# A change to a kernel

A Trainium2 kernel in raw Bass. Each change is traced through the code before it is run; then its result is given, and at the end why.

## The inputs

From the reference program:

~~~python
D_MODEL = 1024
BATCH = 1
SEQ = 1024
DEPTH = 2
DEC_BATCH = 1
DEC_SEQ = 512
PAST_LEN = 128
GRID_W = 64
NA_HEADS = 8
NA_HEAD_DIM = 64
NA_WIN_ROWS = 8
NA_WIN_COLS = 16
NA_W = NA_HEADS * NA_HEAD_DIM
CONV_CH = 512
CONV_WIDTH = 31
MLA_HEADS = 8
MLA_NOPE = 64
MLA_ROPE = 32
MLA_V = 64
Q_LORA = 256
KV_LORA = 128
ROPE_THETA = 10000.0
ATTN_BLOCK = 128
MLA_W = MLA_HEADS * MLA_V
FNET_GROUPS = 4
FNET_GROUP_DIM = 128
FNET_W = FNET_GROUPS * FNET_GROUP_DIM
PLE_DIM = 256
EPS = 1e-6
N_EVEN = (DEPTH + 1) // 2
N_ODD = DEPTH // 2
EVEN_SPLITS = (NA_W, NA_W, NA_W, NA_W, CONV_CH, CONV_CH, CONV_CH)
ODD_SPLITS = (Q_LORA, KV_LORA, MLA_ROPE, MLA_W, FNET_W, FNET_W)
EVEN_IN = sum(EVEN_SPLITS)
ODD_IN = sum(ODD_SPLITS)
kernel_name = "hybrid_natten_conformer_mla_fnet_encoder"
_drawn_inputs = setup_inputs
def setup_inputs(seed: int = 0) -> dict:
    key = jax.random.key(seed)
    ks = jax.random.split(key, 24)
    f32 = jnp.float32
    def nrm(k, shape, fan_in):
        return jax.random.normal(k, shape, f32) * (fan_in ** -0.5)
    def gain(k, shape):
        return 1.0 + 0.02 * jax.random.normal(k, shape, f32)
    return {
        "x_prompt": jax.random.normal(ks[0], (BATCH, SEQ, D_MODEL), f32),
        "x_sample": jax.random.normal(ks[1], (DEC_BATCH, DEC_SEQ, D_MODEL), f32),
        "p_prompt": jax.random.normal(ks[2], (DEPTH, BATCH, SEQ, PLE_DIM), f32),
        "p_sample": jax.random.normal(ks[3], (DEPTH, DEC_BATCH, DEC_SEQ, PLE_DIM), f32),
        "g_pre": gain(ks[4], (DEPTH, D_MODEL)),
        "g_post": gain(ks[5], (DEPTH, D_MODEL)),
        "w_ple": nrm(ks[6], (DEPTH, PLE_DIM, D_MODEL), PLE_DIM),
        "w_ple_gate": nrm(ks[7], (DEPTH, D_MODEL, D_MODEL), D_MODEL),
        "w_in_e": nrm(ks[8], (N_EVEN, D_MODEL, EVEN_IN), D_MODEL),
        "rpb": 0.1 * jax.random.normal(ks[9], (N_EVEN, NA_HEADS, 2 * NA_WIN_ROWS - 1, 2 * NA_WIN_COLS - 1), f32),
        "dw_w": nrm(ks[10], (N_EVEN, CONV_WIDTH, CONV_CH), CONV_WIDTH),
        "dw_b": 0.02 * jax.random.normal(ks[11], (N_EVEN, CONV_CH), f32),
        "cln_g": gain(ks[12], (N_EVEN, CONV_CH)),
        "cln_b": 0.02 * jax.random.normal(ks[13], (N_EVEN, CONV_CH), f32),
        "w_out_e": nrm(ks[14], (N_EVEN, NA_W + CONV_CH, D_MODEL), NA_W + CONV_CH),
        "w_in_o": nrm(ks[15], (N_ODD, D_MODEL, ODD_IN), D_MODEL),
        "q_norm_g": gain(ks[16], (N_ODD, Q_LORA)),
        "kv_norm_g": gain(ks[17], (N_ODD, KV_LORA)),
        "w_uq": nrm(ks[18], (N_ODD, Q_LORA, MLA_HEADS * (MLA_NOPE + MLA_ROPE)), Q_LORA),
        "w_ukv": nrm(ks[19], (N_ODD, KV_LORA, MLA_HEADS * (MLA_NOPE + MLA_V)), KV_LORA),
        "w_out_o": nrm(ks[20], (N_ODD, MLA_W + FNET_W, D_MODEL), MLA_W + FNET_W),
    }
def setup_inputs(seed=0):
    import zlib
    import numpy as np
    out = dict(_drawn_inputs(seed))
    spreads = {}
    factors = {'g_post': 2.951,
     'rpb': 3.265,
     'cln_g': 3.467,
     'cln_b': 3.714,
     'q_norm_g': 8.0,
     'kv_norm_g': 8.0}
    for name, (base, spread) in spreads.items():
        noise = np.random.default_rng([zlib.crc32(name.encode()), seed]).standard_normal(out[name].shape)
        drawn = base * np.exp(spread * noise) if base else spread * noise
        out[name] = __import__('jax').numpy.asarray(drawn.astype(out[name].dtype))
    for name, factor in factors.items():
        out[name] = (out[name] * factor).astype(out[name].dtype)
    return out
~~~

## The kernel

This version passes the check below. Parts that the changes do not touch are left out, as marked.

~~~python
import math
from contextlib import ExitStack
import concourse.bass as bass
from concourse import mybir
import numpy as np
F32 = mybir.dt.float32
F32R = mybir.dt.float32r
ALU = mybir.AluOpType
ACT = mybir.ActivationFunctionType
AX = mybir.AxisListType
P = 128
D = 1024
# ... lines 13 to 17 left out
HALF = 512
# ... lines 19 to 21 left out
PLE = 256
# ... lines 23 to 27 left out
PAIRCOLS = KC * HALF
QCOLS = PAIRCOLS // 4
# ... lines 30 to 37 left out
THREE = ((0, 0), (0, 1), (1, 0))
class Ctx:
# ... lines 40 to 54 left out
    def sem(self, name):
        s = self.nc.alloc_semaphore(name=name)
        self.sems.append(s)
        return s
    def dram(self):
# ... lines 60 to 69 left out
        self.x2 = d("x2", TOK, D)
# ... lines 71 to 74 left out
        self.qs = d("mla_q", HEADS, P, TOK)
        self.kn = d("mla_kn", HEADS, DH, TOK)
# ... lines 77 to 88 stand in the diff
PLE_AT = 214720
SUMS_AT = 229056
class Region:
    def __init__(self, nc, start):
        self.nc, self.at = nc, start
    def sb(self, name, shape, dt=F32):
        off = -(-self.at // 32) * 32
        self.at = off + 4 * math.prod(shape[1:])
        return self.nc.alloc_sbuf_tensor_at(name, list(shape), dt, offset=off)
def tiles_of(ap, t):
    return ap[t * P:(t + 1) * P, :]
def load_quarter(g, sp, n):
    pair = max(i for i in range(len(PAIRS)) if QBASE[i] <= n)
    off = (n - QBASE[pair]) * QCOLS
    if n >= 2:
        sp.wait_ge(g.w_ready, n - 1)
    src = odd_quarter(g, n) if PAIRS[pair][:2] == "o7" else g.wall[WALL.index(PAIRS[pair]), :, off:off + QCOLS]
    sp.dma_start(g.raw[:, n % 2, :], src).then_inc(g.raw_loaded[n % 2], 16)
def split_quarter(g, pool, n):
    pair = max(i for i in range(len(PAIRS)) if QBASE[i] <= n)
    off = (n - QBASE[pair]) * QCOLS
    hi = g.W[0][:, pair % 2, off:off + QCOLS]
    lo = g.W[1][:, pair % 2, off:off + QCOLS]
    raw = g.raw[:, n % 2, :]
    pool.wait_ge(g.raw_loaded[n % 2], 16 * (n // 2 + 1))
    pool.tensor_tensor(hi, raw, g.zero[:, 0:1].broadcast_to([P, QCOLS]), ALU.add).then_inc(g.w_hi, 1)
    pool.wait_ge(g.w_hi, n + 1)
    pool.tensor_tensor(lo, raw, hi.bitcast(F32), ALU.subtract).then_inc(g.w_ready, 1)
def high_quarter(g, act, n):
    pair = max(i for i in range(len(PAIRS)) if QBASE[i] <= n)
    off = (n - QBASE[pair]) * QCOLS
    act.wait_ge(g.raw_loaded[n % 2], 16 * (n // 2 + 1))
    act.copy(g.W[0][:, pair % 2, off:off + QCOLS], g.raw[:, n % 2, :]).then_inc(g.w_hi, 1)
def low_quarter(g, pool, n):
    pair = max(i for i in range(len(PAIRS)) if QBASE[i] <= n)
    off = (n - QBASE[pair]) * QCOLS
    pool.wait_ge(g.w_hi, n + 1)
    pool.tensor_tensor(g.W[1][:, pair % 2, off:off + QCOLS], g.raw[:, n % 2, :],
                       g.W[0][:, pair % 2, off:off + QCOLS].bitcast(F32), ALU.subtract).then_inc(g.w_ready, 1)
# ... lines 128 to 137 left out
def rms_scale(pool, g, ss, n, done, base):
    w = ss.shape[-1]
    pool.tensor_scalar(ss, ss, 1.0 / n, EPS, ALU.mult, ALU.add).then_inc(done, 1)
# ... lines 141 to 146 left out
def project(g, pe, name, fm, order, psum, unit0, free, done, banks=8, width=HALF, step=None):
    for j in range(12):
# ... lines 149 to 151 left out
        for k in range(KC):
# ... lines 153 to 155 left out
            for a, m in THREE:
                if fm:
                    c, b = order[j]
                    mm = pe.matmul(psum[:, u % banks], w_at(g, name, a, k * HALF + c * P, P),
                                   g.XT[m][:, k, b * 512:(b + 1) * 512], start=i == 0, stop=i == 3 * KC - 1)
                else:
                    mm = pe.matmul(psum[:, u % banks, 0:width], g.XT[a][:, k, j * P:(j + 1) * P],
# ... lines 163 to 168 left out
def in_even(g, na, os):
    nc = g.nc
    names = ["u0", "u1", "q", "v", "k", "ga", "gb"]
    sb = g.region(g.after_rows).sb
    stage = sb("ie_stage", [P, 4, HALF])
    stage_hi = sb("ie_stage_hi", [P, 4, HALF], F32R)
    th = sb("ie_tanh", [P, 2, HALF])
# ... lines 176 to 182 left out
    yb = [stage_hi[:, 2].bitcast(F32), stage_hi[:, 3].bitcast(F32), sb("ie_y", [P, HALF])[:]]
    gpre, ss = sb("ie_gpre", [P, KC]), sb("ie_ss", [P, NT])
    first_x = g.region(g.after_rows).sb("ie_x", [P, 4, D])
    x_at = lambda t: first_x[:, t] if t < 4 else g.W_flat[t // 4 - 1][:, 1, t % 4 * D:(t % 4 + 1) * D]
# ... lines 187 to 193 stand in the diff
    for v in range(KC, 3 * KC):
        GROUP_AT.setdefault((2 + (v - KC) // 4, 1 + (v - KC) // 2 % 2 * KC // 2), []).append(v)
# ... lines 196 to 200 left out
    banks = st.enter_context(nc.psum_tensor("ie_ps", [P, 8, HALF], F32))
    ps, ps_n = banks[:, 0:6], banks[:, 6:8]
    ps_c = [banks[:, 5:7].rearrange("p a c -> p (a c)"), banks[:, 7]]
# ... lines 204 to 207 left out
    stored = [g.sem(f"ie_stored{i}") for i in range(4)]
# ... lines 209 to 224 left out
    for kd in kinds:
        by_act.append(by_act[-1] + (kd in ("tanh_u", "copy", "v")))
        by_dve.append(by_dve[-1] + (kd not in ("tanh_u", "v")))
        slot.append(sum(x in ("copy", "gate") for x in kinds[:len(slot)]) if kd in ("copy", "gate") else None)
# ... lines 229 to 235 stand in the diff
    cc, s, rest = 0, 0, 0
    for u, kd in enumerate(kinds):
        for _ in range(3 if kd in ("tanh_u", "v") else 2):
# ... lines 239 to 251 left out
    g.in_even_stored = [(stored[i], lo_out(i, U)) for i in range(4)]
# ... lines 253 to 278 left out
    def _(sp):
# ... lines 280 to 283 left out
        def load_conv(t):
            if t >= 2:
                sp.wait_ge(conv_t, t - 1)
            sp.dma_start(cin[:, t % 2].rearrange("p (c t) -> p c t", c=4),
# ... lines 288 to 293 stand in the diff
                sp.dma_start(g.ident[:], g.c_ident).then_inc(ident_in, 16)
                sp.dma_start(gpre[:], g.g_pre_cols).then_inc(gpre_in, 16)
        for n in range(4):
            sp.dma_start(first_raw(n), g.wall[0, :, n * QCOLS:(n + 1) * QCOLS]).then_inc(w_in[n], 16)
# ... lines 298 to 303 stand in the diff
            for q in range(4):
                if i + 1 < PIDX["out0_a"] and ((0, 2, 4, 6) if i == 0 else (0, 0, 2, 3))[q] == j:
                    os.wait_stored(sp, sum(x < u for x in SUM_LOADS))
# ... lines 307 to 314 left out
            if kd in ("copy", "gate"):
# ... lines 316 to 319 left out
                sp.dma_start(dest(u, 1), stage[:, slot[u] % 4]).then_inc(stored[slot[u] % 4], 16)
# ... lines 321 to 329 left out
            if u == Y0 - 4:
                sp.wait_ge(conv_stored, 16 * 8)
                for i in range(4):
                    sp.wait_ge(hi_stored[i], hi_out(i, U))
                    sp.wait_ge(stored[i], lo_out(i, 60))
# ... lines 335 to 341 left out
    first = lambda part, n: w_at(g, names[0], part, n * QCOLS, QCOLS)
    @g.cur.gpsimd
    def _(pool):
        def mix(j):
# ... lines 346 to 349 left out
            pool.tensor_tensor(at, at, yb[j % 3], ALU.mult).then_inc(mixed, 1)
# ... lines 351 to 359 left out
        for i in range(2):
            pool.sem_inc(g.raw_loaded[i], 32)
# ... lines 362 to 364 left out
        for n in range(4):
            pool.wait_ge(g.w_hi, n + 1)
            pool.tensor_tensor(first(1, n), first_raw(n), first(0, n).bitcast(F32), ALU.subtract).then_inc(g.w_ready, 1)
# ... lines 368 to 387 left out
    def _(act):
# ... lines 389 to 406 left out
        act.activation(x_at(3), x_at(3), ACT.Copy, scale=ss[:, 3:4]).then_inc(last_scaled, 1)
# ... lines 408 to 413 left out
        for u, kd in enumerate(kinds):
# ... lines 415 to 428 left out
                for j in range(2):
                    na.exponents(act, j)
# ... lines 431 to 436 stand in the diff
                w.then_inc(tanhed if kd == "gate" else ev_act, 1)
                if Y0 <= u < Y0 + NT:
# ... lines 439 to 442 left out
                    act.activation(thy, yb[t % 3], ACT.Tanh, scale=2.0).then_inc(y_tanhed, 1)
# ... lines 444 to 451 left out
    def _(dve):
        def scale_rows(b):
            for t in range(4 * b, 4 * b + (4 if b else 3)):
                dve.wait_ge(scaling, 2 * (b + 2) if b else 2 * (t // 2 + 1))
                dve.tensor_scalar(x_at(t), x_at(t), ss[:, t:t + 1], None, ALU.mult).then_inc(scaled, 1)
        def rows_low(v):
            k, b = GROUPS[v]
# ... lines 459 to 466 stand in the diff
        scale_rows(1)
        dve.wait_ge(g.w_ready, 4)
        for p0, p1 in PADS:
            dve.memset(ubuf[:, :, p0:p1], 0.0).then_inc(padded, 1)
        def u_unit(u):
# ... lines 472 to 477 left out
            dve.scalar_tensor_tensor(ubuf[:, cc, UOFF[b]:UOFF[b] + 512], th[:, i % 2], 1.0, ps[:, u % UB],
                                     ALU.add, ALU.mult).then_inc(ev_dve, 1)
        def gate_unit(u):
# ... lines 481 to 483 left out
            if s >= 4:
                dve.wait_ge(stored[s % 4], 16 * (s // 4))
            dve.scalar_tensor_tensor(stage[:, s % 4], th[:, i % 2], 1.0, ps[:, u % UB],
                                     ALU.add, ALU.mult).then_inc(ev_dve, 1)
        def conv_step(cc, s):
# ... lines 489 to 494 left out
            for i in range(2):
# ... lines 496 to 498 left out
                if s == 0:
                    dve.tensor_scalar(out, ubuf[:, cc, at], wconv[:, cc, 0:1], None, ALU.mult).then_inc(taps, 1)
                elif s < TAPS:
                    dve.scalar_tensor_tensor(out, ubuf[:, cc, at.start + s:at.stop + s], wconv[:, cc, s:s + 1], out,
                                             ALU.mult, ALU.add).then_inc(taps, 1)
                else:
                    dve.tensor_scalar(ubuf[:, cc, at], out, 0.5, wconv[:, cc, TAPS:TAPS + 1], ALU.mult, ALU.add).then_inc(taps, 1)
        def low_unit(u):
            sl, n = slot[u] % 4, names[u // 12]
            dve.wait_ge(ev_act, by_act[u + 1])
            if slot[u] >= 4:
                dve.wait_ge(stored[sl], 16 * (slot[u] // 4))
# ... lines 511 to 513 left out
            for at in parts:
                low = dve.scalar_tensor_tensor(dst[at], src[at], SCALE[n], high[at], ALU.mult, ALU.subtract)
            low.then_inc(ev_dve, 1)
        def finish(t):
            y = yb[t % 3]
            dve.wait_ge(y_tanhed, t + 1)
            dve.scalar_tensor_tensor(y, thy, 1.0, y, ALU.add, ALU.mult).then_inc(urow, 1)
        def normalised(t):
            y = yb[t % 3]
            dve.wait_ge(conv_t, t + 1)
            dve.bn_stats(bn[:, t % 2], ps_n[:, t % 2]).then_inc(stats, 1)
# ... lines 525 to 530 stand in the diff
            if t:
                finish(t - 1)
            dve.wait_ge(pooled, 2 * (t + 1))
            if t >= 3:
                dve.wait_ge(mixed, t - 2)
            dve.tensor_scalar(y, ps_n[:, t % 2], mv[:, t % 2, 0:1], mv[:, t % 2, 1:2], ALU.subtract, ALU.mult).then_inc(yrow, 1)
            dve.wait_ge(yrow, 3 * t + 1)
            dve.tensor_tensor(y, y, cln[:, 0], ALU.mult).then_inc(yrow, 1)
            dve.wait_ge(yrow, 3 * t + 2)
            dve.tensor_tensor(y, y, cln[:, 1], ALU.add).then_inc(yrow, 1)
        for u, kd in enumerate(kinds):
# ... lines 542 to 554 left out
            elif kd == "gate":
                if u == U - 1:
                    for j in range(na.FIRST):
                        na.minimum(dve, banks[:, j % 2], j)
# ... lines 559 to 564 left out
    def _(pe):
# ... lines 566 to 572 left out
        def turn_group(v, tiles=range(4)):
            k, b = GROUPS[v]
            pe.wait_ge(scaled, 4 * b + min(tiles[-1] + 1, 3))
            if tiles[-1] == 3:
                pe.wait_ge(last_scaled, 1)
# ... lines 578 to 588 left out
        def before(pe, u):
            if Y0 <= u < Y0 + NT:
                conv_rows(u - Y0)
            if u == U - 1:
# ... lines 593 to 602 stand in the diff
                turn_group(v, tiles)
        for i, n in enumerate(names):
# ... lines 605 to 607 left out
        na.products(pe, banks[:, 0], 2)
    st.close()
NG = NT // 2
class Pipeline:
# ... lines 612 to 618 left out
    def give(self, eng, *names):
        for n in names:
            if self.CREDIT[n]:
                eng.sem_inc(self[n], self.CREDIT[n])
# ... lines 623 to 634 left out
def attention_tail(g, pl, ps_pv, ps_back, pv_sb, sums, rinv, fold, fold_in):
# ... lines 636 to 648 left out
    def dve_norm(dve, h6, q, dst):
        pl.wait(dve, "back", h6 + q + 1)
        pl.wait(dve, "inverted", h6 + q + 1)
        dve.tensor_tensor(dst, ps_back[:, 0:P].rearrange("p (a d) -> p a d", a=2),
                          rinv[:, q % 2].rearrange("p (a o) -> p a o", o=1).broadcast_to([P, 2, DH]),
                          ALU.mult).then_inc(pl["normed"], 1)
# ... lines 655 to 676 left out
        sem = lambda n: g.sem("na_" + n)
# ... lines 678 to 733 left out
def natten(g, even, rows, os):
    nc = g.nc
    with ExitStack() as st:
        region = g.region(g.base)
        sb = lambda name, shape, dt=F32: region.sb("na_" + name, shape, dt)
# ... lines 739 to 755 left out
        sem = lambda n: g.sem("na_" + n)
# ... lines 757 to 771 left out
        def _(sp):
# ... lines 773 to 797 left out
            for h in range(HEADS):
# ... lines 799 to 808 left out
                if h == HEADS - 2:
                    os.wait_stored(sp, os.EARLY)
# ... lines 811 to 819 left out
        def _(pool):
# ... lines 821 to 827 left out
            def split_v(h):
# ... lines 829 to 838 left out
                for i, (b0, b1) in enumerate(((4, 6), (0, 4))):
# ... lines 840 to 843 left out
                    pool.tensor_tensor(part[:, :, :, DH:P], rows(raw)[:, :, b0:b1], part[:, :, :, 0:DH].bitcast(F32),
                                       ALU.subtract).then_inc(vsplit, 1)
# ... lines 846 to 986 left out
        region = g.region(OP_ROWS)
        self.inb = region.sb(f"op{l}_in", [P, 2, 4, HALF])
        self.end = region.at
        before = len(g.sems)
        sem = lambda n: g.sem(f"op{l}_{n}")
# ... lines 992 to 1028 left out
class Ple:
# ... lines 1030 to 1032 left out
        at = g.region(g.after_rows).sb
        self.p = [at(pre + "p_hi", [P, 2, PLE], F32R), at(pre + "p_lo", [P, 2, PLE], F32R)]
        at = g.region(OP_ROWS + 28672).sb
        second = [at(pre + "w_ple_hi1", [P, 2 * HALF], F32R), at(pre + "w_ple_lo1", [P, 2 * HALF], F32R)]
        at = g.region(PLE_AT).sb
# ... lines 1038 to 1041 left out
        sem = lambda n: g.sem(pre + n)
        self.w_in, self.w_split = sem("pw_in"), sem("pw_split")
        self.p_in, self.p_split, self.mm = [sem("pp_in0"), sem("pp_in1")], sem("pp_split"), sem("ple_mm")
# ... lines 1045 to 1058 left out
    def split_rows(self, pool, u):
# ... lines 1060 to 1063 left out
        pool.tensor_tensor(hi, self.p_raw[:, u % 2], self.g.zero[:, 0:1].broadcast_to([P, PLE]), ALU.add).then_inc(self.p_split, 1)
        pool.wait_ge(self.p_split, 2 * u + 1)
        pool.tensor_tensor(lo, self.p_raw[:, u % 2], hi.bitcast(F32), ALU.subtract).then_inc(self.p_split, 1)
# ... lines 1067 to 1069 left out
def out_proj(g, l, rows, ple):
# ... lines 1071 to 1073 left out
    with ExitStack() as st:
        inb, rows_in, side_in, hi, lo = rows.inb, rows.rows_in, rows.side_in, rows.hi, rows.lo
        mix = g.region(rows.end).sb(pre + "mix", [P, 2, HALF])
        region = g.region(rows.end + 8 * D)
        sb = lambda name, shape, dt=F32: region.sb(pre + name, shape, dt)
# ... lines 1079 to 1083 left out
        sem = lambda n: g.sem(pre + n)
# ... lines 1085 to 1089 left out
        stored, x_in, x1_stored = [[sem(f"{n}{i}") for i in range(2)] for n in ("stored", "x_in", "x1_stored")]
# ... lines 1091 to 1093 left out
        def split(kind, t):
# ... lines 1095 to 1115 left out
        def _(sp):
# ... lines 1117 to 1123 left out
            def load_side(t):
                if t >= 8 or l == 0:
                    if l == 0:
                        sp.wait_ge(turned, turn("side", t - 4))
                    else:
                        sp.wait_ge(lo, split("side", t - 4))
# ... lines 1130 to 1132 left out
            for i in range(NT + lag):
# ... lines 1134 to 1146 left out
                if t >= 0:
                    sp.wait_ge(staged, t + 1)
                    sp.dma_start(tiles_of(g.o, t), ost[:, t % 2]).then_inc(stored[t % 2], 16)
# ... lines 1150 to 1152 left out
            def load_x(t):
                s = t % 2
                if t < 2:
                    sp.wait_ge(mixed, NT)
                    sp.wait_ge(stored[s], 16 * NT // 2)
# ... lines 1158 to 1173 left out
        def _(pool):
            def mix_a(t):
# ... lines 1176 to 1179 left out
                pool.tensor_tensor(mix[:, s], inb[:, s, 0], inb[:, s, 1], ALU.mult).then_inc(mixed, 1)
# ... lines 1181 to 1187 left out
            ple.split_rows(pool, 1)
# ... lines 1189 to 1198 left out
        def _(act):
# ... lines 1200 to 1208 left out
            def evict(t):
                src = product_at(t)
                act.wait_ge(mm_done, t + 1)
                if t >= 2:
                    act.wait_ge(stored[t % 2], 16 * (t // 2))
# ... lines 1214 to 1225 left out
            for i in range(2):
                act.wait_ge(stored[i], 16 * NT // 2)
# ... lines 1228 to 1235 left out
        def _(dve):
            def half_lo(kind, t):
# ... lines 1238 to 1240 left out
                dve.wait_ge(hi, split(kind, t))
                dve.tensor_tensor(at(1), src.rearrange("p (k c) -> p k c", c=P), at(0).bitcast(F32), ALU.subtract).then_inc(lo, 1)
            def split_lo(t):
                at = lambda part: g.XT[part][:, :, t * P:(t + 1) * P]
                dve.wait_ge(hi, 2 * NT + t + 1)
                dve.tensor_tensor(at(1), full_at(t).rearrange("p (k c) -> p k c", c=P), at(0).bitcast(F32), ALU.subtract).then_inc(lo, 1)
# ... lines 1247 to 1250 left out
            for step in range(NT + 2):
                if step < NT:
# ... lines 1253 to 1260 left out
                    dve.scalar_tensor_tensor(x1[:, HALF:D], product_at(NT + t), r, gpost[:, HALF:D], ALU.mult, ALU.mult).then_inc(x1_rows, 1)
                    dve.scalar_tensor_tensor(x1[:, 0:HALF], orl[:, s], r, gpost[:, 0:HALF], ALU.mult, ALU.mult).then_inc(x1_rows, 1)
# ... lines 1263 to 1267 left out
        def _(pe):
            def products(c, t, ks, last):
                name = f"out{l}_" + "ab"[c]
                for k in ks:
                    if t == 0 and k % 2 == 0:
                        pe.wait_ge(g.w_ready, QBASE[PIDX[name]] + k // 2 + 1)
                    for a, m in THREE:
# ... lines 1275 to 1278 left out
            def turn_side(t):
# ... lines 1280 to 1282 left out
                if t >= 2:
                    pe.wait_ge(lo, split("side", t - 2))
                rows_turned(pe, rows.side(t), half_at("side", t), g.ident[:], 4).then_inc(turned, 1)
            def side_half(t):
                pe.wait_ge(lo, split("side", t))
# ... lines 1288 to 1293 left out
            def turn_main(t):
                pe.wait_ge(mixed, t + 1)
                if t >= 2:
                    pe.wait_ge(lo, split("main", t - 2))
# ... lines 1298 to 1302 left out
            for t in range(NT):
                if t + 1 < NT:
                    turn_main(t + 1)
                pe.wait_ge(lo, split("main", t))
# ... lines 1307 to 1321 left out
def gate(g, l, ple, od, os, spent):
    nc = g.nc
    pre = f"gt{l}_"
    dst = g.x2 if l == 0 else g.y
    with ExitStack() as st:
        region = g.region(OP_ROWS)
        sb = lambda name, shape, dt=F32: region.sb(pre + name, shape, dt)
        x1 = sb("x1", [P, 3, HALF])
        th = sb("tanh", [P, 2, HALF])
        x2 = sb("x2", [P, 3, HALF])
# ... lines 1332 to 1335 left out
        ps_p = st.enter_context(nc.psum_tensor(pre + "ps_p", [P, 2, HALF], F32))
        ps = st.enter_context(nc.psum_tensor(pre + "ps", [P, 2, HALF], F32))
        ps_t = st.enter_context(nc.psum_tensor(pre + "ps_t", [P, 2, D], F32))
        sem = lambda n: g.sem(pre + n)
        rows_in, gpre_in, x2a_in = [sem(f"rows_in{i}") for i in range(3)], sem("gpre_in"), [sem("x2a_in0"), sem("x2a_in1")]
# ... lines 1341 to 1346 stand in the diff
        g.gate_banks = [(tanhed, U - 1), (x2_rows, 2 * (U - 2) + 1), (tanhed, U), (x2_rows, 2 * (U - 1) + 1)]
        def copy_h(act, t):
# ... lines 1349 to 1357 left out
        def _(sp):
# ... lines 1359 to 1363 left out
            def load(u):
                c, t, s = u // NT, u % NT, u % 3
                if u >= 3:
# ... lines 1367 to 1372 stand in the diff
                sp.wait_ge(stored[t % 3], 16 * (t // 3 + 1))
                if t >= 2:
                    sp.wait_ge(turned, t - 1)
                sp.dma_start(h[:, t % 2, 0:HALF], tiles_of(g.x2, t)[:, 0:HALF]).then_inc(x2a_in[t % 2], 16)
            for u in range(2):
                load(u)
            for u in range(U):
# ... lines 1380 to 1383 left out
                if u == 6:
                    ple.load_weights(sp, 1)
                if u in (9, 13):
                    os.store(sp, os.EARLY + (u - 9) // 4)
                if u in (6, 10):
                    os.load(sp, os.EARLY + (u - 6) // 4, QBASE[PIDX["o7_0"]])
# ... lines 1390 to 1393 left out
                sp.wait_ge(x2_rows, 2 * (u + 1))
                c, t = u // NT, u % NT
                sp.dma_start(tiles_of(dst, t)[:, c * HALF:(c + 1) * HALF], x2[:, u % 3]).then_inc(stored[u % 3], 16)
                if l == 0 and c == 1:
                    load_x2a(t)
            for i in range(3):
                sp.wait_ge(stored[i], 16 * U // 3)
        @g.cur.gpsimd
        def _(pool):
# ... lines 1403 to 1409 left out
            for u in range(2, U):
                ple.split_rows(pool, u)
                if u == 6:
                    pool.wait_ge(ple.mm, 1)
                    pool.wait_ge(tanhed, 1)
                    pool.wait_ge(x2_rows, 1)
                    pool.wait_ge(stored[0], 16)
                    nc.clear_and_free_semaphores(spent)
                if u == 8:
                    ple.split_weights(pool, 1)
                if u in (2, 3, 4, 5):
                    split_quarter(g, pool, second.pop(0))
                if u in (9, 13):
                    os.first_sums(pool, os.EARLY + (u - 9) // 4)
                    os.second_sums(pool, os.EARLY + (u - 9) // 4)
# ... lines 1425 to 1433 left out
        def _(act):
            for done in g.x1_out:
                act.wait_ge(*done)
            for u in range(U + 3):
                if u == 1:
                    g.split_x1(act, NT - 1)
                if u < U:
# ... lines 1441 to 1443 left out
                    elif u >= 2:
                        act.wait_ge(x2_rows, 2 * (u - 2) + 1)
                    act.activation(th[:, u % 2], ps[:, u % 2], ACT.Tanh, scale=0.5).then_inc(tanhed, 1)
                if l == 0 and 1 <= u <= U:
                    v = u - 1
                    act.wait_ge(x2_rows, 2 * (v + 1))
                    act.activation(th[:, v % 2], x2[:, v % 3], ACT.Square, accum_out=ss[:, v // NT, v % NT:v % NT + 1]).then_inc(squared, 1)
# ... lines 1451 to 1453 left out
                if 0 <= u - U + 4 < FIRST_ENTRIES:
                    e = u - U + 4
                    if e == 0:
                        act.wait_ge(ple.mm, NT)
                        act.wait_ge(ple.w_split, 4)
# ... lines 1459 to 1461 left out
        def _(dve):
            def h_row(t):
# ... lines 1464 to 1470 left out
                dve.scalar_tensor_tensor(h[:, t % 2, 0:HALF], h[:, t % 2, 0:HALF], r, gpre[:, 0:HALF], ALU.mult, ALU.mult).then_inc(h_rows, 1)
                dve.scalar_tensor_tensor(h[:, t % 2, HALF:D], x2[:, u % 3], r, gpre[:, HALF:D], ALU.mult, ALU.mult).then_inc(h_rows, 1)
            for u in range(U + 3):
# ... lines 1474 to 1486 stand in the diff
                    h_row(u - NT - 1)
                if 0 <= u - U + 3 < FIRST_ENTRIES:
                    od.low(dve, u - U + 3)
        @g.cur.tensor
        def _(pe):
            def gate_products(u):
# ... lines 1493 to 1501 left out
                for k in range(KC):
                    wait_quarter(g, pe, name, t, k)
                    for a, m in THREE:
# ... lines 1505 to 1508 left out
            def embedding(u):
                c = u // NT
                if u == 0:
# ... lines 1512 to 1517 stand in the diff
                    for a, m in THREE:
                        mm = pe.matmul(ps_p[:, u % 2], ple.p[a][:, u % 2, k * P:(k + 1) * P], ple.w[c][m][:, k * HALF:(k + 1) * HALF],
                                       start=k + a + m == 0, stop=k == PLE // P - 1 and a == 1)
                mm.then_inc(ple.mm, 1)
# ... lines 1522 to 1555 left out
class OddRows:
    def __init__(self, g):
        self.g = g
        at = lambda off, name, *shape, dt=F32: g.region(g.base + off).sb("io_" + name, [P, *shape], dt)
        self.rows = at(0, "rows", KC, TOK)
        self.u = at(49152, "u", 4 * HTOK)
        self.stage, self.th = at(61440, "stage", 4, HALF), at(69632, "tanh", 2, HALF)
# ... lines 1563 to 1569 left out
        sem = lambda n: g.nc.alloc_semaphore(name="io_" + n)
        self.hi, self.lo, self.mm = sem("hi"), sem("lo"), sem("mm")
# ... lines 1572 to 1593 left out
    def low(self, dve, e):
        dve.wait_ge(self.hi, e + 1)
        dve.tensor_tensor(self.part(1, e), self.source(e), self.part(0, e).bitcast(F32), ALU.subtract).then_inc(self.lo, 1)
def odd_quarter(g, n):
# ... lines 1598 to 1600 left out
    if name[0] == "B":
        k, c = int(name[1]) - 1, int(name[2]) - 1
        return g.wall[WALL.index(ODD_PAIRS[group][c]), :, (2 * k + half) * QCOLS:(2 * k + half + 1) * QCOLS]
    return g.odd_sums[group, ODD_SUMS.index(name), :, half * QCOLS:(half + 1) * QCOLS]
class OddSums:
    SLICES, EARLY = 8, 6
    def __init__(self, g):
        self.g = g
        self.raw_in, self.summed, self.stored = [g.nc.alloc_semaphore(name="os_" + n) for n in ("raw_in", "summed", "stored")]
    def load(self, sp, s, w_ready):
        group, k = divmod(s, 4)
        sp.wait_ge(self.g.w_ready, w_ready)
        if s:
            sp.wait_ge(self.stored, 16 * s)
# ... lines 1615 to 1617 left out
    def first_sums(self, pool, s):
        b11, b12, b21, b22 = [self.g.raw_tiles[:, i] for i in range(4)]
        pool.wait_ge(self.raw_in, 32 * (s + 1))
        pool.tensor_tensor(b22, b22, b12, ALU.subtract).then_inc(self.summed, 1)
        pool.wait_ge(self.summed, 4 * s + 1)
        pool.tensor_tensor(b12, b12, b11, ALU.subtract).then_inc(self.summed, 1)
    def second_sums(self, pool, s):
# ... lines 1625 to 1628 left out
        pool.tensor_tensor(b21, b21, b11, ALU.subtract).then_inc(self.summed, 1)
    def store(self, sp, s):
# ... lines 1631 to 1633 left out
        sp.dma_start(dst, self.g.raw_tiles[:]).then_inc(self.stored, 16)
    def wait_stored(self, sp, s):
        if s:
            sp.wait_ge(self.stored, 16 * s)
def in_odd(g, od):
# ... lines 1639 to 1642 left out
    stage, th, rope, ss, tmp, latg = od.stage, od.th, od.rope, od.ss, od.tmp, od.latg
# ... lines 1644 to 1647 left out
    sem = lambda n: g.sem("io_" + n)
# ... lines 1649 to 1652 left out
    kr_stored, lat_in, stored = [sem(f"kr_stored{i}") for i in range(3)], [sem(f"lat_in{i}") for i in range(4)], [sem(f"stored{i}") for i in range(4)]
# ... lines 1654 to 1689 left out
        group, _, x, cols = unit(N)
# ... lines 1691 to 1726 left out
    def _(sp):
        def load_lat(t):
            o = lat_out[t]
            sp.wait_ge(stored[o % 4], 16 * (o // 4 + 1))
# ... lines 1731 to 1738 left out
        def store(o):
            if is_lat(o):
                sp.wait_ge(latent_ops, LAT * (lat_tile(o) + 1))
                sp.dma_start(dest(o), stage[:, o % 4, 0:LATS]).then_inc(stored[o % 4], 16)
# ... lines 1743 to 1747 left out
            sp.dma_start(dest(o), at_stage(o)).then_inc(stored[o % 4], 16)
# ... lines 1749 to 1770 left out
        for i in range(4):
            sp.wait_ge(stored[i], 16 * len(range(i, len(outs), 4)))
    @g.cur.gpsimd
    def _(pool):
# ... lines 1775 to 1784 left out
        for N in range(ODD_UNITS):
            group, i, j, _ = unit(N)
            if N == block_unit(4):
# ... lines 1788 to 1790 left out
                pool.wait_ge(stored[0], 16)
                nc.clear_and_free_semaphores(old)
                pool.sem_inc(g.cleared, 1)
# ... lines 1794 to 2011 left out
        region = g.region(g.base)
        sb = lambda name, shape, dt=F32: region.sb("ml_" + name, shape, dt)
# ... lines 2014 to 2043 left out
        region = g.region(ml.end)
        sb = lambda name, shape, dt=F32: region.sb("mla_" + name, shape, dt)
# ... lines 2046 to 2064 left out
def latent_fnet(g, la, ml, fs):
    nc = g.nc
    st = ExitStack()
    at = g.region(ml.end).sb
    NS = 5
    stage = [at(f"la_stage{i}", [P, TOK]) for i in range(NS)]
    qscale = g.region(g.base + 52224).sb("la_qscale", [P, TOK])
    at = g.region(g.base + 114048).sb
# ... lines 2073 to 2076 left out
    at = g.region(end + 2560).sb
# ... lines 2078 to 2091 left out
    sem = lambda n: g.sem("la_" + n)
    scale_in, mm_done, by_act, by_dve, stored = sem("scale_in"), sem("mm"), sem("by_act"), sem("by_dve"), [sem(f"stored{i}") for i in range(NS)]
    sem = lambda n: g.sem("fn_" + n)
# ... lines 2095 to 2623 left out
        at = lambda off, name, *shape, dt=F32: g.region(g.base + off).sb("bl_" + name, [P, *shape], dt)
# ... lines 2625 to 2630 left out
        self.G, self.x2, self.p_raw = at(101376, "g", 2, HALF), at(105472, "x2", 3, HALF), at(111616, "p_raw", 2, PLE)
        self.th, self.x1 = at(130048, "tanh", 2, HALF), at(134144, "x1", 3, HALF)
# ... lines 2633 to 2635 left out
        sem = lambda n: g.sem("bl_" + n)
        self.side_in, self.main_copied, self.copied = [sem("side_in0"), sem("side_in1")], sem("main_copied"), sem("copied")
        self.gate_in = [sem("gate_in0"), sem("gate_in1")]
        self.hi, self.lo, self.mm = sem("hi"), sem("lo"), sem("mm")
# ... lines 2640 to 2706 left out
        sem = lambda n: g.sem("wb_" + n)
# ... lines 2708 to 2760 left out
    def at(self, w, part, k=None):
        slot, half = divmod(w % 4, 2)
        off = 2 * half * QCOLS
        return self.g.W[part][:, slot, off:off + 2 * QCOLS] if k is None else self.g.W[part][:, slot, off + k * HALF:off + (k + 1) * HALF]
# ... lines 2765 to 2769 left out
def out_and_gate(g, bl, wb):
# ... lines 2771 to 2773 left out
    with ExitStack() as st:
# ... lines 2775 to 2778 left out
        sem = lambda n: g.sem("og_" + n)
# ... lines 2780 to 2782 left out
        rows_in, stored = [sem(f"rows_in{i}") for i in range(3)], [sem(f"stored{i}") for i in range(3)]
        gate_taken, totalled, tanhed, x2_rows = sem("gate_taken"), sem("totalled"), sem("tanhed"), sem("x2_rows")
# ... lines 2785 to 2956 left out
        def _(dve):
# ... lines 2958 to 3023 left out
            def row(e):
# ... lines 3025 to 3030 left out
                x2 = bl.x2[:, s]
# ... lines 3032 to 3123 left out
def build(nc, io, phases=99):
    with ExitStack() as stack:
        g = Ctx(nc, stack)
        g.x, g.y, g.wall, g.dw, g.xt3, g.cln = (io[n] for n in ("x", "y", "wall", "dw", "xt3", "cln"))
        g.lat_g, g.p_fm, g.w_ple = io["lat_g"], io["p_fm"], io["w_ple"]
# ... lines 3129 to 3150 left out
        region = g.region(g.base)
# ... lines 3152 to 3154 left out
        def even_layer():
# ... lines 3156 to 3161 left out
            ple = Ple(g, 0)
# ... lines 3163 to 3175 left out
def lay_out(inputs):
# ... lines 3177 to 3181 left out
    p_fm = np.concatenate([f["p_prompt"][:, 0], f["p_sample"][:, 0]], 1).reshape(2, NT, P, PLE // P, P).transpose(0, 1, 4, 3, 2)
    w_ple = f["w_ple"].reshape(2, PLE // P, P, 2, HALF).transpose(0, 2, 3, 1, 4)
# ... lines 3184 to 3192 left out
    by = {
        "u0": pair(np.concatenate(ublk(0) + ublk(1), 1)), "u1": pair(np.concatenate(ublk(2) + ublk(3), 1)),
        "q": pair(q), "v": pair(v), "k": pair(k), "ga": pair(ga), "gb": pair(gb),
        "lat": pair(np.concatenate([cq, ckv, kr, swap(kr), np.zeros((D, 64), np.float32)], 1)),
        "gc": pair(gc), "f": pair(fi), "gd": pair(gd),
    }
# ... lines 3199 to 3263 left out
~~~

## The check

Each version is built for the chip and then run in the instruction-level simulator with its race detector on. The run must end, and the outputs must be finite and agree with the reference within bounds. A version can fail by a data race, a semaphore race, a deadlock, NaN or inf, wrong values, a read of memory that it has not written, or a refusal by the build. The simulator fills memory that was never written with NaN and refuses most reads of bytes that still belong to an earlier tile. The race detector takes semaphore waits and drains, with what follows from them, as order. Queue order serves between TensorE's matmuls and transposes, except in the row-tile case below; on another engine it does not order a compute instruction's write after an earlier compute instruction's read, whatever the distance. It also counts as data races, when nothing orders them, two engines on one PSUM bank and 32-partition quadrant, reads included; two matmuls from different row tiles of one tiling mode into one bank and quadrant; and two Pool instructions in which different Q7 cores both read or both write the same 16 partitions, the cores being counted from each operand's start partition. A wait on an engine's compute instruction covers its earlier compute instructions. Most reads of SBUF or PSUM bytes last written under another tensor's name are refused, padding included.

## Change 1, to the kernel above

~~~diff
--- before.py
+++ after.py
@@ -77,12 +77,14 @@
         self.kr = d("mla_kr", ROPE, TOK)
         self.vv = d("mla_v", TOK, HALF)
         self.dmix = d("fnet_out", 4, P, TOK)
+        self.embedded = d("embedded", EMBEDDED, P, HALF)
         self.odd_sums = d("odd_sums", 2, 4, P, 2 * QCOLS)
         self.blocks = d("weight_blocks", 2, 7, 2, P, 2 * QCOLS)
     def region(self, start):
         return Region(self.nc, start)
     def sb(self, name, shape, dt=F32):
         return self.stack.enter_context(self.nc.sbuf_tensor(name, shape, dt))
+EMBEDDED = 3
 ROWS_BYTES = 2 * KC * TOK * 4
 EARLY = 204064
 OP_ROWS = 177856
@@ -187,7 +189,17 @@
     first_raw = lambda n: g.raw[:, n] if n < 2 else g.early[:, (n - 2) * QCOLS:(n - 1) * QCOLS]
     ident_in, x_in, gpre_in = g.sem("ident_in"), [g.sem(f"ie_x_in{t}") for t in range(NT)], g.sem("ie_gpre_in")
     zeroed, w_in = g.sem("zeroed"), [g.sem(f"ie_w_in{n}") for n in range(4)]
-    last_scaled, blank = g.sem("ie_last_scaled"), g.sem("ie_blank")
+    last_scaled = g.sem("ie_last_scaled")
+    at = g.region(EARLY + 8 * QCOLS).sb
+    pw = [at("ie_w_ple_hi", [P, 2 * HALF], F32R), at("ie_w_ple_lo", [P, 2 * HALF], F32R)]
+    pp = [at("ie_p_hi", [P, EMBEDDED, PLE], F32R), at("ie_p_lo", [P, EMBEDDED, PLE], F32R)]
+    at = g.region(EARLY + 8 * QCOLS + 8 * HALF).sb
+    pw_raw = at("ie_w_ple_raw", [P, 2 * HALF])
+    pp_raw = g.region(EARLY + 8 * QCOLS + 16 * HALF + 4 * EMBEDDED * PLE).sb("ie_p_raw", [P, EMBEDDED, PLE])
+    embed_in, embed_split, embed_mm, embed_out, g.embed_stored = [
+        g.sem("ie_embed_" + n) for n in ("in", "split", "mm", "out", "stored")]
+    embed_at = [th[:, 0], th[:, 1], yb[2]]
+    EMBED_BANK = (6, 7, 1)
     squared, scaled, scaling, htr, h_hi, h_lo = [g.sem("ie_" + n) for n in ("squared", "scaled", "scaling", "htr", "h_hi", "h_lo")]
     GROUPS = [(k, b) for b in range(NB) for k in range(KC)]
     GROUP_AT = {(0, k): [KC // 2 + k] for k in range(KC // 2)}
@@ -229,7 +241,6 @@
         hi_slot.append(sum(x in ("copy", "v") for x in kinds[:len(hi_slot)]) if kd in ("copy", "v") else None)
     n_tanh = [sum(x in ("tanh_u", "gate") for x in kinds[:i]) for i in range(U + 1)]
     tanh_used = [by_dve[u + 1 + (kd == "tanh_u")] for u, kd in enumerate(kinds) if kd in ("tanh_u", "gate")]
-    WARM = 24
     SUM_LOADS = [18, 30, 33, 42, 45, 54]
     CONV_IN, CONV_LAG = [8, 12, 18, 24], 2
     tap_plan, conv_end = [[] for _ in kinds], []
@@ -288,6 +299,8 @@
                          g.conv[:, :, t * P:(t + 1) * P].rearrange("c p t -> p c t")).then_inc(cin_in[t % 2], 16)
         def load_x(t):
             sp.dma_start(x_at(t), tiles_of(g.x, t)).then_inc(x_in[t], 16)
+        sp.dma_start(pw_raw[:], g.w_ple[0, :, 0]).then_inc(embed_in, 16)
+        sp.dma_start(pp_raw[:], g.p_fm[0, 0:EMBEDDED].rearrange("t p c -> p t c")).then_inc(embed_in, 16)
         for t in range(4):
             load_x(t)
             if t == 1:
@@ -298,6 +311,9 @@
         for t in range(4, NT):
             load_x(t)
         sp.dma_start(wconv[:], g.dw).then_inc(cw_in, 16)
+        for e in range(EMBEDDED):
+            sp.wait_ge(embed_out, e + 1)
+            sp.dma_start(g.embedded[e], embed_at[e]).then_inc(g.embed_stored, 16)
         for u, kd in enumerate(kinds):
             n, j = names[u // 12], u % 12
             i = PIDX[n]
@@ -431,6 +447,8 @@
             act.wait_ge(mm_done, u + 1)
             if kd in ("tanh_u", "gate"):
                 i = n_tanh[u]
+                if i == 0:
+                    act.wait_ge(g.embed_stored, 16 * EMBEDDED)
                 if i >= 2:
                     act.wait_ge(ev_dve, tanh_used[i - 2])
                 w = act.activation(th[:, i % 2], ps[:, u % UB], ACT.Tanh, scale=0.5)
@@ -459,8 +477,16 @@
             dve.wait_ge(h_hi, v + 1)
             dve.scalar_tensor_tensor(g.XT[1][:, k, b * 512:(b + 1) * 512], turned_at(v), gpre[:, k:k + 1],
                                      g.XT[0][:, k, b * 512:(b + 1) * 512].bitcast(F32), ALU.mult, ALU.subtract).then_inc(h_lo, 1)
-        dve.memset(th[:, 0, 0:P], 0.0).then_inc(blank, 1)
+        dve.wait_ge(embed_in, 32)
+        dve.tensor_copy(pw[0][:], pw_raw[:]).then_inc(embed_split, 1)
+        dve.tensor_copy(pp[0][:], pp_raw[:]).then_inc(embed_split, 1)
+        dve.wait_ge(embed_split, 2)
+        dve.tensor_tensor(pp[1][:], pp_raw[:], pp[0][:].bitcast(F32), ALU.subtract).then_inc(embed_split, 1)
+        dve.tensor_tensor(pw[1][:], pw_raw[:], pw[0][:].bitcast(F32), ALU.subtract).then_inc(embed_split, 1)
         scale_rows(0)
+        for e in range(EMBEDDED):
+            dve.wait_ge(embed_mm, e + 1)
+            dve.tensor_copy(embed_at[e], banks[:, EMBED_BANK[e]]).then_inc(embed_out, 1)
         dve.wait_ge(gpre_in, 16)
         for v in range(KC):
             rows_low(v)
@@ -525,6 +551,7 @@
             dve.wait_ge(stats, 2 * t + 1)
             dve.bn_aggr(mv[:, t % 2], bn[:, t % 2]).then_inc(stats, 1)
             if t == 0:
+                dve.wait_ge(g.embed_stored, 16 * EMBEDDED)
                 dve.wait_ge(cln_in, 32)
                 dve.tensor_scalar(cln, cln, 0.25, None, ALU.mult).then_inc(cln_ready, 1)
                 dve.wait_ge(cln_ready, 1)
@@ -593,10 +620,16 @@
                 for j in range(2):
                     pe.wait_ge(ev_dve, by_dve[U - 3 + j])
                     na.products(pe, banks[:, j], j)
+            if u == 1:
+                pe.wait_ge(embed_out, EMBEDDED)
             free(pe, u)
-        pe.wait_ge(blank, 1)
-        for _ in range(WARM):
-            pe.matmul(banks[:, 7, 0:P], th[:, 0, 0:P], th[:, 0, 0:P], start=True, stop=True)
+        for e in range(EMBEDDED):
+            pe.wait_ge(embed_split, 4)
+            for k in range(PLE // P):
+                for a, m in THREE:
+                    mm = pe.matmul(banks[:, EMBED_BANK[e]], pp[a][:, e, k * P:(k + 1) * P], pw[m][:, k * HALF:(k + 1) * HALF],
+                                   start=k + a + m == 0, stop=k == PLE // P - 1 and a == 1)
+            mm.then_inc(embed_mm, 1)
         pe.wait_ge(ident_in, 16)
         for tiles in (range(2), range(2, 4)):
             for v in range(4):
@@ -1341,6 +1374,7 @@
         mm_done, tanhed, x2_rows, squared, pooled = sem("mm"), sem("tanhed"), sem("x2_rows"), sem("squared"), sem("pooled")
         stored = [sem(f"stored{i}") for i in range(3)]
         h_rows, turned, copied = sem("h_rows"), sem("turned"), sem("copied")
+        embedded_in = [sem(f"embedded_in{e}") for e in range(EMBEDDED)]
         U, AHEAD = 2 * NT, 8
         g.h_copied, g.h_turned, g.gate_mm = (copied, NT), (turned, NT), (mm_done, U)
         g.x2_out = [(s, 16 * U // 3) for s in stored]
@@ -1367,6 +1401,9 @@
                     sp.wait_ge(x2_rows, 2 * (u - 2))
                 cols = slice(c * HALF, (c + 1) * HALF)
                 sp.dma_start(x1[:, s], tiles_of(g.x1, t)[:, cols]).then_inc(rows_in[s], 16)
+                if u < EMBEDDED:
+                    sp.wait_ge(g.embed_stored, 16 * EMBEDDED)
+                    sp.dma_start(x2[:, s], g.embedded[u]).then_inc(embedded_in[u], 16)
                 if u >= 2:
                     ple.load_rows(sp, u)
             def load_x2a(t):
@@ -1474,13 +1511,17 @@
                 if u < U:
                     s = u % 3
                     dve.wait_ge(tanhed, u + 1)
-                    dve.wait_ge(ple.mm, u + 1)
+                    if u < EMBEDDED:
+                        dve.wait_ge(embedded_in[u], 16)
+                    else:
+                        dve.wait_ge(ple.mm, u + 1)
                     dve.wait_ge(rows_in[s], 16 * (u // 3 + 1))
                     if u >= 3:
                         dve.wait_ge(stored[s], 16 * (u // 3))
                         if l == 0:
                             dve.wait_ge(squared, u - 2)
-                    dve.scalar_tensor_tensor(x2[:, s], th[:, u % 2], 1.0, ps_p[:, u % 2], ALU.add, ALU.mult).then_inc(x2_rows, 1)
+                    e = x2[:, s] if u < EMBEDDED else ps_p[:, u % 2]
+                    dve.scalar_tensor_tensor(x2[:, s], th[:, u % 2], 1.0, e, ALU.add, ALU.mult).then_inc(x2_rows, 1)
                     dve.wait_ge(x2_rows, 2 * u + 1)
                     dve.scalar_tensor_tensor(x2[:, s], x2[:, s], 0.5, x1[:, s], ALU.mult, ALU.add).then_inc(x2_rows, 1)
                 if l == 0 and 0 <= u - NT - 1 < NT:
@@ -1512,6 +1553,9 @@
                     pe.wait_ge(*g.rows_split)
                 pe.wait_ge(ple.p_split, 2 * (u + 1))
                 pe.wait_ge(ple.w_split, 2 * (c + 1))
+                if u < EMBEDDED:
+                    pe.sem_inc(ple.mm, 1)
+                    return
                 if u >= 2:
                     pe.wait_ge(x2_rows, 2 * (u - 2) + 1)
                 for k in range(PLE // P):
~~~

### Trace

1. Hunks in order.
 - `g.embedded`: new DRAM [3, P, 512]; `EMBEDDED = 3`.
 - in_even setup: drops `blank`; adds `pw`, `pp`, `pw_raw`, `pp_raw` near EARLY, five semaphores, `embed_at`, and `EMBED_BANK = (6, 7, 1)`.
 - Constants: `WARM` goes.
 - SP: two loads on `embed_in`; three stores to `g.embedded`.
 - ACT: the first tanh waits for `g.embed_stored`.
 - DVE: four split operations, three PSUM copies, one wait at `t == 0` in the y rows.
 - PE: 18 matmuls replace 24 warm ones; a wait before unit 1.
 - gate: three `embedded_in`; SP loads into x2; DVE takes operand `e`; PE does `sem_inc(ple.mm, 1)` for u < 3.

2. Addresses. QCOLS = 8*512/4 = 1024.
 - EARLY + 8192 = 212256. `pw[0]` is 212256..216352 and `pw[1]` 216352..220448.
 - `pp[0]` has 3*256*4 = 3072 bytes, 220448..223520; `pp[1]` is 223520..226592.
 - `pw_raw` starts at 212256 + 4096 = 216352, exactly `pw[1]`. `pp_raw` starts at 212256 + 8192 + 3072 = 223520, exactly `pp[1]`.
 - The end 226592 is below SUMS_AT 229056 and below 229376, the 224 KiB of a partition.

3. Does the shared memory of raw and low half break the split? `tensor_copy(pw[0], pw_raw)` and `tensor_copy(pp[0], pp_raw)` increment `embed_split` to 2. `dve.wait_ge(embed_split, 2)` orders the in-place writes after both copies' reads. Each subtraction reads raw under the name DMA wrote, and writes the same element address. The Trainium skill warns of overlap in two-port modes for single-source operations; `tensor_tensor` has no such mode, and the copies have disjoint operands. After the low write only `pw[1]` and `pp[1]` are read. This closes.

4. Is the input complete? Two DMAs share `embed_in`, and the wait is for their whole total, 32. No intermediate value is used. `pp_raw` is [P, 3, 256], matching the rearranged tiles 0..2. `w_ple[0, :, 0]` is column half 0. Their declared DRAM ranks are in left-out lines. In lay_out the axes are (layer, tile, row in chunk, chunk, token) and (layer, row, half, chunk, column), which agree with `k * P` and `k * HALF`.

5. Products: for e = 0, k = 0 the terms (0,0), (0,1), (1,0) run with start on the first; k = 1 ends with a == 1, stop. The same for e = 1 and 2. Banks 6, 7 and 1 hold one group of 512 columns each, so no group clears another's bits. PE waits `embed_split` 4, all splits. Matmul operands are F32R. F32R output from a VectorE instruction already appears in `rows_low`; how a copy rounds to F32R the Trainium skill does not say. If a copy did not round, the low half would be zero and precision would fall; no printed line decides it.

6. Who follows on those SBUF bytes? DVE memsets the `ubuf` pads after `g.w_ready` 4, which suggests `ubuf` shares the early raw bytes and perhaps these. DVE has by then waited `embed_mm` 3, so all PE reads of `pw` and `pp` are finished; its own split operations are covered since PE waited for them. Where ACT's initial squares are written lies in left-out lines.

7. PSUM reuse. Copies read banks 6, 7, 1 after `embed_mm` 1, 2, 3. Unit 0 uses bank 0; unit 1 uses bank 1 and PE first waits `embed_out` 3. Could a turn group take one of the banks sooner? `turn_group(v)` waits for `scaled`, and `scale_rows(0)` precedes the copies on DVE, so that wait alone does not cover them. The bank map `turned_at` is left out. The GROUP_AT entries (0, k), k = 0..3, give group 4 + k after group k, which suits reuse of four banks; beyond that, nothing can be claimed. Any group gated by `h_lo` is safe, because `rows_low` comes after the copies on DVE.

8. Removed warm-up: `memset ... blank` goes with `pe.wait_ge(blank, 1)`. No other printed line waits on `blank` or reads the zeros.

9. Staging. The copies go to `th[:, 0]`, `th[:, 1]` and `yb[2]`. `first_x` occupies 4*1024*4 = 16384 bytes from after_rows, exactly stage plus stage_hi; `th` follows, so x rows are clear of it. `yb[2]` is the separate `ie_y`. SP waits `embed_out` e + 1, then stores. The first tanh, i = 0, waits 48, covering th[1] at i = 1 by ACT's order of waits. For `yb[2]`, DVE waits 48 at t = 0, before y row 2. All three stores must land for 48.

10. Cycle in in_even? SP has issued x rows, weights and wconv before it waits for `embed_out`. DVE needs `embed_in`, scaling of x rows 0..2, and `embed_mm`. PE's products need only `embed_split`. ACT meets the stored wait at its first unit, while SP stores before its unit loop. No link runs backwards.

11. gate, SP: load(0) and load(1) before the loop, load(2) in it. Each waits 48 and writes x2 slot u, on its own semaphore. Sizes: x1 177856..184000, th ..188096, x2 ..194240. The old `inb` covers 177856..194240, so x2 lies on its slot 1. Previously DVE first wrote x2 after `tanhed`, thus after ACT's `g.x1_out` waits. Now SP writes earlier. Its x1 load already lands in inb bytes and its source is g.x1, so some waits must stand in left-out lines ahead of `load`; whether they cover every reader of 188096..194240 is not visible.

12. gate, DVE: u = 0 waits `embedded_in[0]` 16, reads x2[:, 0] and th, writes x2[:, 0] in place; u = 2 likewise; u = 3 waits `ple.mm` 4 and reads ps_p[:, 1]. x2 slot 0 is not loaded again, since u = 3 fails `u < EMBEDDED`. The name is the same for DMA and read.

13. `ple.mm`: values 1, 2, 3 come from PE's sequencer, 4 onwards from matmuls. Without a wait or drain before it that covers them, a sequencer increment is no completion signal for earlier matmuls, as the Trainium skill's PSUM page warns. Does a wait rely on it as one? The DVE waits for u < 3 are gone, and skipped embeddings read neither `ple.p` nor ps_p, so freeing a p slot early is harmless. Increments remain in order, and value 4 can only be reached by embedding 3. At u = 3 PE waits `x2_rows` 3, at u = 4 `x2_rows` 5.

14. Clearing of `spent`: Pool's `ple.mm` 1 no longer proves all earlier matmuls complete. It also waits `tanhed` 1; that tanh consumes a gate matmul, whose completion covers PE's earlier increments. `stored[0]` 16 comes from SP's store 0. If load(2) stands in the lines before `wait_ge(x2_rows, 2 * (u + 1))`, as load(u + 2) naturally would, all SP waits on `embed_stored` precede the clear.

15. Semaphores rise by four in in_even and three in gate. The total cannot be formed.

16. Weighing: every printed ordering closes. The riskiest new access is SP's early DMA into gate's x2, resting on left-out waits; next are banks 6 and 7 against the turn groups, which `h_lo` or the bank map must close. The riskiest one closed in print is the reuse of the embed SBUF bytes, closed by `dve.wait_ge(embed_mm, e + 1)`. No certain fault emerges, so the forecast is a pass, with a data race as the main alternative.

Verdict before the run: it passes the check (chance of passing: 68 in 100).

### Result

The version passed the check.

## Why change 1 passed

A near version failed with a semaphore race:

~~~text
SemaphoreRace: DVE (I-9417) waits for semaphore $236 gt0_embedded_in >= 16, which can be met by SP (I-8806) (incremented it to 16) and also by SP (I-8812) (incremented it to 48): on hardware the wait may pass after either.
~~~

From that version to this one:

~~~diff
--- before.py
+++ after.py
@@ -1375,5 +1375,5 @@
         stored = [sem(f"stored{i}") for i in range(3)]
         h_rows, turned, copied = sem("h_rows"), sem("turned"), sem("copied")
-        embedded_in = sem("embedded_in")
+        embedded_in = [sem(f"embedded_in{e}") for e in range(EMBEDDED)]
         U, AHEAD = 2 * NT, 8
         g.h_copied, g.h_turned, g.gate_mm = (copied, NT), (turned, NT), (mm_done, U)
@@ -1404,5 +1404,5 @@
                 if u < EMBEDDED:
                     sp.wait_ge(g.embed_stored, 16 * EMBEDDED)
-                    sp.dma_start(x2[:, s], g.embedded[u]).then_inc(embedded_in, 16)
+                    sp.dma_start(x2[:, s], g.embedded[u]).then_inc(embedded_in[u], 16)
                 if u >= 2:
                     ple.load_rows(sp, u)
@@ -1513,5 +1513,5 @@
                     dve.wait_ge(tanhed, u + 1)
                     if u < EMBEDDED:
-                        dve.wait_ge(embedded_in, 16 * (u + 1))
+                        dve.wait_ge(embedded_in[u], 16)
                     else:
                         dve.wait_ge(ple.mm, u + 1)
~~~

The easiest place to break was the fetch of the stored embeddings in gate. `load(u)` issues `sp.dma_start(x2[:, s], g.embedded[u])` for u = 0, 1, 2. The printed lines make SP wait before each one only for `g.embed_stored`, and none makes it wait for the previous fetch, so they can be in flight together. Each fetch has its own `embedded_in[u]`, and DVE waits `embedded_in[u]` >= 16, the full count of that one DMA.

The near version put all three on one `embedded_in` with thresholds `16 * (u + 1)`. Its message names the >= 16 wait, which I-8806 (raising it to 16) or I-8812 (raising it to 48) can meet. The Trainium skill's DMA page gives the reason: up to 16 engines post their increments independently, so two DMAs in flight on one semaphore can fill a count before the earlier one has landed. On a chip that could let DVE read a stale x2 slot (not run). The message itself supplies the race rule.

The other shared semaphores of the change are waited on only at their totals: `embed_in` at 32 for two loads, `g.embed_stored` at 16 * 3 = 48 for three stores. No partial count is used there. Elsewhere `embed_out`, `embed_mm` and `embed_split` order the copies and the in-place splits.

The trace in hindsight. Steps 11 and 12 decided it: each fetch has "its own semaphore"; step 4 and step 9 likewise found waits only at the totals 32 and 48. Step 11 did not say what one shared semaphore would have done.

Steps 7 (turn groups against banks 6 and 7), 11 (readers of the old `inb` bytes), 14 (place of `load(2)`) and 15 (semaphore total) rested on left-out lines, and the F32R rounding doubt in step 5 on what the Trainium skill does not say. The pass settles these for the check: no bank race, no early overwrite, no refusal for semaphores, values within bounds. It does not settle them for the chip.

To carry over. When a change adds several DMAs that may be in flight together, check that each wait for one of them uses a semaphore of its own, and that any wait on a shared one counts every increment that is ordered neither after the wait nor after the increments it counts.
